# A change to a kernel

A Trainium2 kernel in raw Bass. Each change is traced through the code before it is run; then its result is given, and at the end why.

## The inputs

From the reference program:

~~~python
D_MODEL = 1024
BATCH = 1
SEQ = 128
DEPTH = 2
DEC_BATCH = 1
DEC_SEQ = 256
PAST_LEN = 128
GRID_W = 64
EPS = 1e-6
SSD_HEADS = 16
SSD_HEAD_DIM = 64
D_INNER = SSD_HEADS * SSD_HEAD_DIM
SSD_GROUPS = 2
HEADS_PER_GROUP = SSD_HEADS // SSD_GROUPS
SSD_STATE = 128
SSD_CONV = 3
SSD_CHUNK = 128
CONV_CH = D_INNER + 2 * SSD_GROUPS * SSD_STATE
MLA_HEADS = 16
Q_LORA = 384
KV_LORA = 256
QK_NOPE = 64
ROPE_DIM = 32
V_DIM = 64
ROPE_THETA = 10000.0
Q_BLOCK = 128
ATTN_SCALE = (QK_NOPE + ROPE_DIM) ** -0.5
FFT_GROUPS = 4
FFT_GROUP_W = 256
FFT_W = FFT_GROUPS * FFT_GROUP_W
D_FF = 2816
FFN_CONV = 3
N_BRANCH = 3
OFF_XBC = D_INNER
OFF_DT = OFF_XBC + CONV_CH
OFF_QD = OFF_DT + 2 * SSD_HEADS
OFF_KVD = OFF_QD + Q_LORA
OFF_FFT = OFF_KVD + KV_LORA + ROPE_DIM
IN_COLS = OFF_FFT + FFT_W
kernel_name = "hybrid_ssd_mla_fnet_diffusion_step"
~~~

The reference program's inputs, by name, type and shape:

~~~text
x_prompt: float32 [1, 128, 1024]
x_sample: float32 [1, 256, 1024]
cache_ckv: float32 [1, 2, 128, 256]
cache_kpe: float32 [1, 2, 128, 32]
state_ssm: float32 [1, 2, 2, 16, 64, 128]
c: float32 [1, 1024]
c_ctx: float32 [1024]
w_ada: float32 [2, 1024, 6144]
b_ada: float32 [2, 6144]
g_pre_mix: float32 [2, 1024]
g_post_mix: float32 [2, 1024]
g_pre_ffn: float32 [2, 1024]
g_post_ffn: float32 [2, 1024]
w_in: float32 [2, 1024, 4288]
w_gate: float32 [2, 1024, 3072]
b_gate: float32 [2, 3072]
w_o: float32 [2, 1024, 1024]
conv_ssd_w: float32 [2, 3, 1536]
conv_ssd_b: float32 [2, 1536]
dt_bias: float32 [2, 2, 16]
a_log: float32 [2, 2, 16]
d_skip: float32 [2, 16]
g_ssd_norm: float32 [2, 1024]
w_ssd_out: float32 [2, 1024, 1024]
g_q_norm: float32 [2, 384]
w_q_up: float32 [2, 384, 1536]
g_kv_norm: float32 [2, 256]
w_kv_up: float32 [2, 256, 2048]
w_mla_out: float32 [2, 1024, 1024]
w_fft_out: float32 [2, 1024, 1024]
w_up: float32 [2, 1024, 5632]
conv_ffn_w: float32 [2, 3, 5632]
conv_ffn_b: float32 [2, 5632]
w_down: float32 [2, 2816, 1024]
~~~

## The kernel

This version passes the check below. Parts that the changes do not touch are left out, as marked.

~~~python
from contextlib import ExitStack
import numpy as np
import concourse.bass as bass
from concourse import mybir
F32 = mybir.dt.float32
F32R = mybir.dt.float32r
BF16 = mybir.dt.bfloat16
ALU = mybir.AluOpType
ACT = mybir.ActivationFunctionType
AX = mybir.AxisListType
P = 128
LAYERS = 2
CTX, LAT, PAST = 128, 256, 128
T = CTX + LAT
KEYS = T + PAST
D = 1024
DB = D // P
# ... lines 18 to 22 left out
QL, KVL = 384, 256
QB, KVB = QL // P, KVL // P
XBC_B = 12
FF_B = 22
FF_H = FF_B // 2
# ... lines 28 to 31 left out
SEGS = ((0, CTX), (CTX, T))
CHUNKS = T // P
PROB = 3 * LAT + CTX
RING = 4
AHEAD = 2
STAGES = {}
TILES = 0
# ... lines 39 to 41 left out
    STAGES[_name] = (TILES, _count)
# ... lines 43 to 57 left out
for _name, _count in (("ident", 128), ("tri", 256), ("ones", 128), ("rope", T), ("dft_ch", 2 * 512),
# ... lines 59 to 62 left out
N_DFT = N_CONSTS - N_KEPT
class Signal:
    def __init__(self, sem, per_layer):
# ... lines 66 to 72 stand in the diff
    ctx = ExitStack()
    with ctx:
# ... lines 75 to 78 left out
        def signal(name, per_layer):
            return Signal(sem(name), per_layer)
# ... lines 81 to 89 left out
        coef = sb("coef", [P, 6, DB, 2])
        h_hi = sb("h_hi", [P, DB, T], F32R)
        h_lo = sb("h_lo", [P, DB, T], F32R)
        in_hi = sb("in_hi", [P, DB * T + KVB * KEYS + QB * T], F32R)
        in_lo = sb("in_lo", [P, DB * T + KVB * KEYS + QB * T], F32R)
        y_hi, y_lo = (v[:, 0:FF_H * T].rearrange("p (k n) -> p k n", k=FF_H) for v in (in_hi, in_lo))
        kvq_hi, kvq_lo = (v[:, DB * T:] for v in (in_hi, in_lo))
        wide = sb("wide", [P, DB, T])
        mix = sb("mix", [P, DB, T])
        root = sb("root", [P, T])
        rstd = sb("rstd", [P, T])
# ... lines 101 to 104 left out
        low = mix[:, 0:KVB + QB, :]
# ... lines 106 to 148 left out
        ps = ctx.enter_context(nc.psum_tensor("ps", [P, 8, 512], F32))
# ... lines 150 to 157 left out
        ones = const("ones")
# ... lines 159 to 166 left out
        q_lo = kvq_lo[:, KVB * KEYS:].rearrange("p (k n) -> p k n", k=QB)
# ... lines 168 to 172 left out
        used = signal("used", TILES)
        taken = signal("taken", TILES)
# ... lines 175 to 181 stand in the diff
        side_used = signal("side_used", SIDE)
# ... lines 183 to 189 stand in the diff
        kvq_hi_made = signal("kvq_hi_made", 5)
        kvq_lo_made = signal("kvq_lo_made", 5)
        y_value = signal("y_value", 2 * DB)
        y_hi_made = signal("y_hi_made", 4 * DB + FF_B)
        y_lo_made = signal("y_lo_made", 4 * DB + FF_B)
# ... lines 195 to 243 left out
        ch_made = signal("ch_made", CHUNKS * GROUPS)
        ch_taken = signal("ch_taken", CHUNKS * GROUPS)
# ... lines 246 to 254 stand in the diff
        mixed = signal("mixed", 1 + 2 * DB)
        dve_chain = signal("dve_chain", DVE_LINKS)
        act_chain = signal("act_chain", ACT_LINKS)
        def through(eng, stage, body):
            t, count = STAGES[stage]
            first, end = t, t + count
            while t % RING and t < end:
                body(t, t // RING, t % RING, t - first)
                t += 1
            turns = (end - t) // RING
            if turns > 1:
                with eng.Fori(0, turns) as r:
                    for j in range(RING):
                        body(r * RING + (t + j), r + t // RING, j, r * RING + (t + j - first))
                t += turns * RING
            while t < end:
                body(t, t // RING, t % RING, t - first)
# ... lines 272 to 277 stand in the diff
            settle(dve, dve_marks)
            return dve.engine_nop()
        def spread(ap, n):
            return ap.unsqueeze(2).broadcast_to([ap.shape[0], ap.shape[1], n])
        def repeat(ap, n):
            return ap.unsqueeze(1).broadcast_to([ap.shape[0], n, ap.shape[1]])
        def ssd(pe, L):
            for c in range(CHUNKS):
# ... lines 286 to 288 left out
                if c == 1:
                    pe.wait_ge(rows_out.sem, rows_out.at(L, 5))
# ... lines 291 to 306 left out
            pe.matmul(ps[:, 3, 96:192], ones, dts[:, 1, :], start=True, stop=True).then_inc(acum_sums.sem, 1)
# ... lines 308 to 337 left out
            def rows(u):
                c, g, d = UNITS[u]
                if u >= 2:
                    pe.wait_ge(decay_ready.sem, decay_ready.at(L, u - 1))
                for h in range(HALF):
                    bank = ps[:, 4 + 2 * (u % 2) + h // 4, :]
                    if h % 4 == 0:
                        pe.matmul(bank, ident_bf[:, :], repeat(far_bf[:, d, :], 4), start=True, stop=False)
                    at = c * 32 + d * 16 + g * HALF + h
                    for i in range(3):
                        m = pe.matmul(bank[:, h % 4 * P:(h % 4 + 1) * P],
                                      dta_parts[:, i, at:at + 1].broadcast_to([P, P]), tri_bf[:, d, :],
                                      start=False, stop=(h % 4 == 3 and i == 2))
                m.then_inc(rows_made.sem, 1)
# ... lines 352 to 367 left out
        def attention(pe, L, half, product, weights, tile_in):
            t0 = STAGES[f"heads{half}"][0]
            for i in range(4):
# ... lines 371 to 377 left out
                m.then_inc(used.sem, 1)
            for i in range(2):
# ... lines 380 to 384 left out
                m.then_inc(used.sem, 1)
            for i in range(2):
                t = t0 + 6 + i
                tile_in(L, t)
                for s in range(KEYS // P):
                    cols = slice(s * P, (s + 1) * P)
                    parts = []
# ... lines 392 to 395 left out
                m.then_inc(used.sem, 1)
# ... lines 397 to 447 left out
        def fourier(pe, L):
# ... lines 449 to 459 left out
            for b in range(DB):
                g, w = b // 2, (b % 2) * P
                if b >= 4:
                    pe.wait_ge(y_lo_made.sem, y_lo_made.at(L, 2 * DB + b - 3))
# ... lines 464 to 474 left out
        def up_stage(eng, half, body):
            t, count = STAGES[f"up{half}"]
            first, end = t, t + count
# ... lines 478 to 505 left out
        def lagged(eng, first, count, body):
            for t in range(first, first + RING):
                body(t, t // RING, t % RING, t - first)
            sub_stage(eng, first + RING, count - RING, lambda t, turn, j, k: body(t, turn, j, k + RING))
# ... lines 510 to 513 left out
        def gates(L, act, refill, stage, branch):
            def body(t, turn, j, k, i, is_gate):
                refill(L, t, turn, j)
                if is_gate:
                    act.wait_ge(taken.sem, taken.at(L, t + AHEAD))
                    act.activation(gate[:, :], ps[:, 2 * (j % 2), 0:T], ACT.Sigmoid,
                                   bias=param_at("b_gate", i + branch * DB, 1, 0)).then_inc(gate_made.sem, 1)
            pairs(act, stage, body)
        def pairs(eng, stage, body):
            t, count = STAGES[stage]
            first, end = t, t + count
# ... lines 525 to 536 left out
        def ssd_act(L, act, link):
# ... lines 538 to 552 left out
            for u, (c, g, d) in enumerate(UNITS):
# ... lines 554 to 558 left out
                for h in range(HALF):
                    at = c * 32 + d * 16 + g * HALF + h
                    m = act.activation(decay[:, u % 2 * HALF + h, :],
                                       ps[:, 4 + 2 * (u % 2) + h // 4, h % 4 * P:(h % 4 + 1) * P], ACT.Exp,
                                       bias=dts[:, 3, at:at + 1])
                m.then_inc(decay_ready.sem, 1)
        def attention_act(L, act, refill, half):
# ... lines 566 to 589 left out
            def max_row(h):
                act.wait_ge(max_turned.sem, max_turned.at(L, base + h + 1))
                act.activation(q_t[96:97, h, :], ps[96:97, 6, 0:T], ACT.Copy, scale=-1.0).then_inc(max_in.sem, 1)
# ... lines 593 to 606 left out
        def o_hi(L, b):
            nc.scalar.wait_ge(o_ready.sem, o_ready.at(L, 2 * b + 2))
            nc.scalar.activation(y_hi[:, b, :], wide[:, b, :], ACT.Copy).then_inc(y_hi_made.sem, 1)
        def y_los(L, n, value):
            dve = nc.vector
            for k in range(DB):
                dve.wait_ge(y_hi_made.sem, y_hi_made.at(L, n * DB + k + 1))
                dve.tensor_tensor(y_lo[:, k, :], value(k), y_hi[:, k, :].bitcast(F32), ALU.subtract)\
                   .then_inc(y_lo_made.sem, 1)
        def merge(L, stage, branch):
            dve = nc.vector
            def body(t, turn, j, k, i, is_gate):
# ... lines 619 to 621 left out
                if is_gate:
                    dve.wait_ge(gate_made.sem, gate_made.at(L, i + branch * DB + 1))
                    after(dve).then_inc(taken.sem, 1)
                    return
                dve.wait_ge(used.sem, used.at(L, t + 1))
                bank = ps[:, 2 * (j % 2), 0:T]
                if branch == 0:
                    dve.tensor_tensor(mix[:, i, :], gate[:, :], bank, ALU.mult).then_inc(taken.sem, 1)
                else:
                    dve.wait_ge(mixed.sem, mixed.at(L, i + (1 + (branch - 1) * DB)))
                    dve.tensor_tensor(gated[:, :], gate[:, :], bank, ALU.mult).then_inc(taken.sem, 1)
                    dve.wait_ge(taken.sem, taken.at(L, t + 1 + AHEAD))
                    dve.tensor_tensor(mix[:, i, :], mix[:, i, :], gated[:, :], ALU.add).then_inc(mixed.sem, 1)
            pairs(dve, stage, body)
            if branch == 0:
                after(dve).then_inc(mixed.sem, 1)
        def ssd_dve(L, dve, link):
# ... lines 639 to 732 left out
            for u, (c, g, d) in enumerate(UNITS):
                dve.wait_ge(decay_ready.sem, decay_ready.at(L, u + 1))
                buf = decay[:, u % 2 * HALF:(u % 2 + 1) * HALF, :]
                dve.tensor_tensor(buf, buf, repeat(cb[:, 2 * c + g, :], HALF), ALU.mult).then_inc(weighted.sem, 1)
# ... lines 737 to 743 left out
        def attention_dve(L, dve, link, split, tick_taken, half):
            t0 = STAGES[f"heads{half}"][0]
            for i in range(4):
# ... lines 747 to 755 left out
                dve.tensor_tensor(q_t[64:96, 2 * i:2 * i + 2, :], ps[64:96, b:b + 2, 0:T], repeat(rope[64:96, :], 2),
                                  ALU.mult).then_inc(q_rot.sem, 1)
                dve.wait_ge(q_rot.sem, q_rot.at(L, n + 2))
                tick_taken()
                dve.tensor_tensor(q_t[64:96, 2 * i:2 * i + 2, :], q_t[64:96, 2 * i:2 * i + 2, :], rot[64:96, :, :],
                                  ALU.add).then_inc(q_rot.sem, 1)
# ... lines 762 to 773 left out
            def o_lo(b):
                dve.wait_ge(y_hi_made.sem, y_hi_made.at(L, DB + b + 1))
                dve.tensor_tensor(y_lo[:, b, :], wide[:, b, :], y_hi[:, b, :].bitcast(F32), ALU.subtract)\
                   .then_inc(y_lo_made.sem, 1)
# ... lines 778 to 783 left out
            def normalise(h):
                dve.wait_ge(o_made.sem, o_made.at(L, base + h + 1))
                bank = ps[:, 4 + h % 2, 0:T]
# ... lines 787 to 808 left out
        def _(sp):
# ... lines 810 to 820 left out
        def _(pool):
# ... lines 822 to 824 left out
            def side_load(L, g):
                if g == 4:
                    pool.wait_ge(h_lo_made.sem, h_lo_made.at(L, DB))
# ... lines 828 to 841 left out
            with pool.Fori(0, LAYERS) as L:
# ... lines 843 to 858 left out
                pool.dma_start(o_ckv[L], ckv[:, :, 0:CTX]).then_inc(stored, 16)
# ... lines 860 to 871 left out
                settle(pool, pool_marks)
                pool.memset(v_tok[:, :, :, 1, :], 1.0).then_inc(kpe_spread.sem, 1)
                pool.wait_ge(kpe_spread.sem, kpe_spread.at(L, 2))
                settle(pool, pool_marks)
                pool.tensor_copy(k_t[64:96, :, :], repeat(kpe[64:96, :], HALF)).then_inc(kpe_spread.sem, 1)
                pool.wait_ge(o_made.sem, o_made.at(L, HEADS))
                settle(pool, pool_marks)
# ... lines 879 to 885 stand in the diff
            for j in range(AHEAD):
                pool.wait_ge(arrived[j].sem, 16 * (LAYERS * TURNS + 1))
        @block.tensor
        def _(pe):
            def product(out, blocks, first=True, last=True):
                for i, (ah, al, bh, bl) in enumerate(blocks):
                    start, stop = first and i == 0, last and i == len(blocks) - 1
                    pe.matmul(out, ah, bh, start=start, stop=False)
                    pe.matmul(out, ah, bl, start=False, stop=False)
                    m = pe.matmul(out, al, bh, start=False, stop=stop)
                return m
            def weights(j, k, n=P, at=None):
                lo = k * P if at is None else at
                return w_hi[:, j % AHEAD, lo:lo + n], w_lo[:, j % AHEAD, lo:lo + n]
            def tile_in(L, t):
                pe.wait_ge(lo_made.sem, lo_made.at(L, t + 1))
# ... lines 902 to 924 stand in the diff
                pe.wait_ge(side_in[g % 2].sem, side_in[g % 2].at(L, SIDE_ARRIVED[g]))
                for i in range(SIDE_TILES):
                    if g in (4, 5):
                        tile = side_three[g][:, i * 1024:(i + 1) * 1024] if i < 3 else side_last
                    else:
                        tile = side_slot[g % 2][:, i, :]
                    for kk in range(DB):
                        m = pe.matmul(ps[0:8, 5 + g % 2, 0:P], cond_pad[:, kk, 6 - 2 * i:14 - 2 * i],
                                      tile[:, kk * P:(kk + 1) * P], start=(i == 0 and kk == 0),
                                      stop=(i == SIDE_TILES - 1 and kk == DB - 1))
                m.then_inc(side_used.sem, 1)
            def columns(L, v):
                pe.wait_ge(rows_out.sem, rows_out.at(L, 2 * v + 2))
                if v:
                    pe.wait_ge(cols_taken.sem, cols_taken.at(L, v))
                for p in range(2):
                    m = pe.matmul(ps[:, 4, 8 * p:8 * p + 8], mod_rows[:, p, :], ident[0:8, 0:8], start=True, stop=True)
                m.then_inc(cols_made.sem, 1)
            pe.wait_ge(loaded, 48)
            pe.wait_ge(cond_ready, 2)
            pe.wait_ge(side_used.sem, 2)
# ... lines 946 to 1002 stand in the diff
                        pe.wait_ge(y_lo_made.sem, y_lo_made.at(L, 4 * DB + half * FF_H + 1 + k))
                        for b in range(DB):
                            wh, wl = weights(j, b)
                            m = product(ps[:, b, 0:T], [(wh, wl, y_hi[:, k, :], y_lo[:, k, :])],
                                        first=(k == 0), last=(k == FF_H - 1))
                        m.then_inc(used.sem, 1)
                    t0 = STAGES[f"down{half}"][0]
                    for k in range(FF_H):
# ... lines 1011 to 1018 stand in the diff
            def link(L, ins):
                steps[0] += 1
                ins.then_inc(act_chain.sem, 1)
                act.wait_ge(act_chain.sem, act_chain.at(L, steps[0]))
            def refill(L, t, turn, j):
                act.wait_ge(used.sem, used.at(L, t + 1))
                nxt = (j + AHEAD) % RING
                act.wait_ge(arrived[nxt].sem, arrived[nxt].at(L, 16 * (turn + (j + AHEAD) // RING + 1)))
                act.activation(w_hi[:, j % AHEAD, :], raw[:, nxt, :], ACT.Copy).then_inc(hi_made.sem, 1)
            def idle(L, stage):
                through(act, stage, lambda t, turn, j, k: refill(L, t, turn, j))
            def rows(L, g):
                act.wait_ge(side_used.sem, side_used.at(L, g + 3))
# ... lines 1032 to 1043 stand in the diff
            act.activation(cond_pad[:, :, 6:8], cond[:, :, :], ACT.Silu).then_inc(cond_ready, 1)
            for t in range(AHEAD):
                act.wait_ge(arrived[t].sem, 16)
# ... lines 1047 to 1058 stand in the diff
                       .then_inc(conv_mid.sem, 1)
                def xbc_silu(j, k):
                    act.wait_ge(conv_done.sem, conv_done.at(L, k + 1))
                    act.activation(xbc[:, k, :], conv[:, j % 2, :], ACT.Silu).then_inc(silu_done.sem, 1)
                def proj(t, turn, j, k):
                    refill(L, t, turn, j)
                    if not (isinstance(k, int) and k < 2):
# ... lines 1066 to 1069 left out
                t0 = STAGES["proj"][0]
                lagged(act, t0, XBC_B, proj)
                for k in range(XBC_B, 18):
                    t = t0 + k
                    refill(L, t, t // RING, t % RING)
                    if k == XBC_B:
                        xbc_silu(k - 1, k - 1)
                        bank = ps[:, 2 * (t % 2), :]
# ... lines 1078 to 1089 stand in the diff
                ssd_act(L, act, link)
# ... lines 1091 to 1104 stand in the diff
                def f_tile(t, turn, j, k):
                    refill(L, t, turn, j)
                    act.activation(wide[:, k, :], ps[:, 2 * (j % 2), 0:T], ACT.Copy).then_inc(f_ready.sem, 1)
                through(act, "f", f_tile)
                for i in range(CHUNKS * GROUPS):
                    act.wait_ge(ch_made.sem, ch_made.at(L, i + 1))
                    act.activation(f_ch[:, i // GROUPS, i % GROUPS, :], ps[:, 4 + i % 4, :], ACT.Copy)\
                       .then_inc(ch_taken.sem, 1)
                for b in range(DB):
# ... lines 1114 to 1137 stand in the diff
                        if a:
                            act.wait_ge(conv_done.sem, conv_done.at(L, k + (XBC_B + base + 1)))
                            act.activation(gate[:, :], conv[:, j % 2, :], ACT.Silu).then_inc(silu_done.sem, 1)
                        else:
                            act.wait_ge(ag_value.sem, ag_value.at(L, i + (half * FF_H + 1)))
                            act.activation(y_hi[:, i, :], gated[:, :], ACT.Copy).then_inc(y_hi_made.sem, 1)
                    def up(t, turn, j, k, a, i, half=half, base=base):
                        refill(L, t, turn, j)
                        first = isinstance(k, int)
                        if a and not (first and k < 2):
                            act.wait_ge(silu_done.sem, silu_done.at(L, i + (XBC_B + DB + half * FF_H)))
                        if not a and not (first and k < 2):
                            act.wait_ge(ag_value.sem, ag_value.at(L, i + half * FF_H))
                        centre(L, j, "ffn_w", "ffn_b", k + base)
                        if not (first and k == 0):
# ... lines 1153 to 1168 stand in the diff
            steps = [0]
            def link(L, ins):
                steps[0] += 1
                ins.then_inc(dve_chain.sem, 1)
                dve.wait_ge(dve_chain.sem, dve_chain.at(L, steps[0]))
# ... lines 1174 to 1177 left out
            def lo_part(out, value, hi):
                return dve.tensor_tensor(out, value, hi.bitcast(F32), ALU.subtract)
            def tick_taken():
                after(dve).then_inc(taken.sem, 1)
# ... lines 1182 to 1196 stand in the diff
                out = coef[:, 3 * which + (1, 0, 2)[kind], :, :]
                m = dve.tensor_tensor(out if kind == 0 else mod[:, :, :],
                                      ps[:, 4, 0:16].rearrange("p (k s) -> p k s", s=2),
                                      spread(param("b_ada", v * DB, DB), 2), ALU.add)
                m.then_inc(cols_taken.sem, 1)
                dve.wait_ge(cols_taken.sem, cols_taken.at(L, v + 1))
                if kind == 1:
                    link(L, dve.scalar_tensor_tensor(
                        out=out, in0=mod[:, :, :], scalar=1.0,
                        in1=spread(param(("g_pre_mix", "g_pre_ffn")[which], 0, DB), 2), op0=ALU.add, op1=ALU.mult))
                elif kind == 2:
# ... lines 1208 to 1220 stand in the diff
                for lo, hi in SEGS:
                    m = dve.scalar_tensor_tensor(out=buf[:, lo + 1:hi], in0=bank[:, lo:hi - 1],
                                                 scalar=param_at(w_name, k, 3, 0), in1=buf[:, lo + 1:hi],
                                                 op0=ALU.mult, op1=ALU.add)
                m.then_inc(conv_left.sem, 1)
                dve.wait_ge(conv_left.sem, conv_left.at(L, n + 1))
                for lo, hi in SEGS:
                    m = dve.scalar_tensor_tensor(out=buf[:, lo:hi - 1], in0=bank[:, lo + 1:hi],
# ... lines 1229 to 1237 left out
            for d in range(2):
                dve.tensor_copy(tri_bf[:, d, :], tri[d])
                dve.tensor_scalar(far_bf[:, d, :], tri[d], 1.0, 1e30, ALU.subtract, ALU.mult)
# ... lines 1241 to 1244 left out
                   .then_inc(lo_made.sem, 1)
            for _ in range(AHEAD):
# ... lines 1247 to 1259 stand in the diff
                    taps(L, k, j, "conv_w", k, None)
                t0 = STAGES["proj"][0]
# ... lines 1262 to 1266 left out
                bank = ps[:, 2 * (j % 2), :]
                dve.tensor_tensor(gated[64:96, :], bank[32:64, 0:T], rope[32:64, :], ALU.mult).then_inc(kpe_ready.sem, 1)
                dve.tensor_tensor(kpe[64:96, 0:T], bank[64:96, 0:T], rope[64:96, :], ALU.mult).then_inc(kpe_ready.sem, 1)
                dve.wait_ge(kpe_ready.sem, kpe_ready.at(L, 2))
                tick_taken()
                dve.tensor_tensor(kpe[64:96, 0:T], kpe[64:96, 0:T], gated[64:96, :], ALU.add).then_inc(kpe_ready.sem, 1)
                for k in range(KVB + QB):
# ... lines 1274 to 1276 left out
                    dve.wait_ge(used.sem, used.at(L, t + 1))
                    dve.tensor_copy(low[:, k, :], ps[:, 2 * (j % 2), 0:T]).then_inc(taken.sem, 1)
# ... lines 1279 to 1282 left out
                after(dve).then_inc(ckv_ready.sem, 1)
                for k in range(KVB):
                    after(dve).then_inc(kvq_value.sem, 1)
# ... lines 1286 to 1289 left out
                for k in range(QB):
                    dve.scalar_tensor_tensor(out=low[:, KVB + k, :], in0=low[:, KVB + k, :], scalar=param("g_q", k),
                                             in1=rstd[:, :], op0=ALU.mult, op1=ALU.mult).then_inc(kvq_value.sem, 1)
                for k in range(QB):
                    dve.wait_ge(kvq_hi_made.sem, kvq_hi_made.at(L, KVB + k + 1))
                    lo_part(q_lo[:, k, :], low[:, KVB + k, :], q_hi[:, k, :]).then_inc(kvq_lo_made.sem, 1)
                ssd_dve(L, dve, link)
                def z_tile(t, turn, j, k):
                    split(L, t, turn, j)
                    dve.wait_ge(silu_done.sem, silu_done.at(L, XBC_B + k + 1))
                    dve.tensor_tensor(wide[:, k, :], wide[:, k, :], conv[:, j % 2, :], ALU.mult).then_inc(y_value.sem, 1)
# ... lines 1301 to 1303 left out
                for k in range(DB):
                    dve.scalar_tensor_tensor(out=wide[:, k, :], in0=wide[:, k, :], scalar=param("g_ssd", k),
                                             in1=rstd[:, :], op0=ALU.mult, op1=ALU.mult).then_inc(y_value.sem, 1)
# ... lines 1307 to 1312 left out
                through(dve, "f", lambda t, turn, j, k: (split(L, t, turn, j),
# ... lines 1314 to 1316 left out
                merge(L, "out_fft", 2)
                y_los(L, 3, lambda k: mix[:, k, :])
                through(dve, "w_o", lambda t, turn, j, k: (split(L, t, turn, j),
                                                          dve.wait_ge(wo_ready.sem, wo_ready.at(L, k + 1)),
# ... lines 1321 to 1331 stand in the diff
                        dve.wait_ge(y_hi_made.sem, y_hi_made.at(L, i + (4 * DB + half * FF_H + 1)))
                        lo_part(y_lo[:, i, :], gated[:, :], y_hi[:, i, :]).then_inc(y_lo_made.sem, 1)
                    def up(t, turn, j, k, a, i, half=half):
                        split(L, t, turn, j)
                        taps(L, k + (XBC_B + half * FF_B), j, "ffn_w", k + half * FF_B, None)
                        if a:
                            if not (isinstance(i, int) and i == 0):
                                ag_lo(i - 1)
                        else:
                            if not (isinstance(i, int) and i == 0):
                                dve.wait_ge(y_lo_made.sem, y_lo_made.at(L, i + (4 * DB + half * FF_H)))
                            dve.wait_ge(silu_done.sem, silu_done.at(L, i + (XBC_B + DB + half * FF_H + 1)))
                            dve.tensor_tensor(gated[:, :], gate[:, :], conv[:, j % 2, :], ALU.mult)\
# ... lines 1345 to 1366 stand in the diff
    i = np.arange(n)
    angle = 2 * np.pi * ((i[:, None] * i[None, :]) % n) / n
    return np.cos(angle) * scale, np.sin(angle) * scale
# ... lines 1370 to 1374 left out
def constant_tables():
    out = np.zeros((P, N_CONSTS), np.float32)
    def put(name, value):
        at, n = CONSTS[name]
# ... lines 1379 to 1395 left out
    _, sign = rope_swap()
# ... lines 1397 to 1402 left out
def pack_weights(w):
    tiles = np.zeros((LAYERS * TILES, P, 1024), np.float32)
    swap, _ = rope_swap()
# ... lines 1406 to 1413 left out
        def cols(matrix, at, n=P):
# ... lines 1415 to 1433 left out
        for half in range(2):
# ... lines 1435 to 1451 left out
def pack_params(w):
    out = np.zeros((LAYERS, P, N_PARAMS), np.float32)
    def put(name, value):
        at, n = PARAMS[name]
        out[:, :, at:at + n] = value.transpose(1, 0, 2)
    def columns(v):
        return v.reshape(LAYERS, -1, P).transpose(2, 0, 1)
# ... lines 1459 to 1507 left out
~~~

## The check

Each version is built for the chip and then run in the instruction-level simulator with its race detector on. The run must end, and the outputs must be finite and agree with the reference within bounds. A version can fail by a data race, a semaphore race, a deadlock, NaN or inf, wrong values, a read of memory that it has not written, or a refusal by the build. The simulator fills memory that was never written with NaN and refuses most reads of bytes that still belong to an earlier tile.

## Change 1, to the kernel above

~~~diff
--- before.py
+++ after.py
@@ -66,7 +66,9 @@
         self.sem, self.per_layer = sem, per_layer
     def at(self, layer, n):
         return layer * self.per_layer + n
-DVE_LINKS = 61
+NORM_BLOCKS = (DB, KVB, QB, DB, DB, DB, DB)
+DOWN_ORDER = (7, 0, 1, 2, 3, 4, 5, 6)
+DVE_LINKS = 57
 ACT_LINKS = 0
 def build_program(nc, a_x, a_cond, a_state, a_ckv, a_kpe, a_params, a_consts, a_weights, a_ada,
                   o_x, o_ckv, o_kpe, o_state):
@@ -175,7 +177,7 @@
         ready = sem("ready")
         cond_ready = sem("cond_ready")
         pool_marks, pe_marks, dve_marks = sem("pool_marks"), sem("pe_marks"), sem("dve_marks")
-        squares = signal("squares", 7)
+        squares = signal("squares", sum(NORM_BLOCKS))
         sums = signal("sums", 7)
         roots = signal("roots", 7)
         side_in = [Signal(sem(f"side_in{i}"), 112) for i in range(2)]
@@ -183,7 +185,10 @@
         rows_out = signal("rows_out", SIDE)
         cols_made = signal("cols_made", SIDE // 2)
         cols_taken = signal("cols_taken", SIDE // 2)
+        cols_used = signal("cols_used", 2)
+        scaled_by = signal("scaled_by", 4 * DB)
         h_value = signal("h_value", 2 * DB)
+        h_latent = signal("h_latent", 2 * DB)
         h_hi_made = signal("h_hi_made", 2 * DB)
         h_lo_made = signal("h_lo_made", 2 * DB)
         kvq_value = signal("kvq_value", 5)
@@ -246,9 +251,10 @@
         pos_made = signal("pos_made", DB)
         wo_ready = signal("wo_ready", DB)
         down_made = signal("down_made", 2)
-        down_taken = signal("down_taken", 2)
-        x_ready = signal("x_ready", 1)
-        x_mid = signal("x_mid", 1)
+        down_taken = signal("down_taken", 1 + DB)
+        down_taken_act = signal("down_taken_act", 1)
+        x_ready = signal("x_ready", DB)
+        x_mid = signal("x_mid", DB)
         dt_abs = signal("dt_abs", 1)
         dt_exp = signal("dt_exp", 2)
         to_end = signal("to_end", 1)
@@ -272,6 +278,12 @@
                 t += 1
         def at_tile(slot, name="raw"):
             return raw[:, slot % RING, :]
+        def anew(eng, L):
+            number = eng.alloc_register()
+            eng.reg_mov(number, L)
+            return eng.snap(number, min_val=0, max_val=LAYERS - 1)
+        def squares_at(L, n, i):
+            return squares.at(L, sum(NORM_BLOCKS[:n - 1]) + i)
         def settle(eng, mark):
             eng.sem_inc(mark, 1)
         def after(dve):
@@ -879,7 +891,7 @@
                 pool.dma_start(dft, a_consts[:, N_KEPT:]).then_inc(dft_in.sem, 16)
                 for g in range(6, SIDE):
                     side_load(L, g)
-            pool.wait_ge(x_ready.sem, LAYERS * x_ready.per_layer)
+            pool.wait_ge(x_ready.sem, x_ready.at(LAYERS, DB))
             pool.dma_start(o_x, x[:, :, :]).then_inc(stored, 16)
             pool.wait_ge(stored, 16 * (2 * LAYERS + 1))
             pool.wait_ge(state_out.sem, LAYERS * 32)
@@ -902,23 +914,37 @@
                 pe.wait_ge(taken.sem, taken.at(L, t + 1))
             def bank(j):
                 return 2 * (j % AHEAD)
-            def project(L, stage, hi, lo, n=T):
+            def tile_product(t, j, hi, lo, parts=None):
+                for kk in range(DB):
+                    if parts:
+                        pe.wait_ge(parts[0].sem, parts[1] + kk)
+                    m = product(ps[:, bank(j), 0:T], [(*weights(j, kk), hi[:, kk, :], lo[:, kk, :])],
+                                first=(kk == 0), last=(kk == DB - 1))
+                m.then_inc(used.sem, 1)
+            def project(L, stage, hi, lo, parts=None, behind=None):
                 def body(t, turn, j, k):
                     tile_in(L, t)
-                    product(ps[:, bank(j), 0:n], [(*weights(j, kk), hi[:, kk, 0:n], lo[:, kk, 0:n])
-                                                  for kk in range(DB)]).then_inc(used.sem, 1)
-                through(pe, stage, body)
-            def norm_sum(L, n, blocks, sq):
-                pe.wait_ge(squares.sem, squares.at(L, n))
-                for kk in range(blocks):
-                    m = pe.matmul(ps[:, 7, 0:T], ones, sq[:, kk, :], start=(kk == 0), stop=(kk == blocks - 1))
-                m.then_inc(sums.sem, 1)
-            def out_project(L, stage):
+                    tile_product(t, j, hi, lo, parts if isinstance(k, int) and k == 0 else None)
+                    if behind:
+                        behind(k)
+                if parts and STAGES[stage][0] % RING == 0:
+                    lagged(pe, *STAGES[stage], body)
+                else:
+                    through(pe, stage, body)
+            def norm_sum(L, n, sq, order=None, only=None):
+                blocks = NORM_BLOCKS[n - 1]
+                order = order or range(blocks)
+                for i in range(blocks) if only is None else only:
+                    pe.wait_ge(squares.sem, squares_at(L, n, i + 1))
+                    m = pe.matmul(ps[:, 7, 0:T], ones, sq[:, order[i], :], start=(i == 0), stop=(i == blocks - 1))
+                    if i == blocks - 1:
+                        m.then_inc(sums.sem, 1)
+            def out_project(L, stage, branch):
                 def body(t, turn, j, k):
                     tile_in(L, t)
-                    hi, lo = (h_hi, h_lo) if j % 2 == 0 else (y_hi, y_lo)
-                    product(ps[:, bank(j), 0:T], [(*weights(j, kk), hi[:, kk, :], lo[:, kk, :])
-                                                  for kk in range(DB)]).then_inc(used.sem, 1)
+                    first = isinstance(k, int) and k == 1
+                    tile_product(t, j, *((h_hi, h_lo) if j % 2 == 0 else (y_hi, y_lo)),
+                                 (y_lo_made, y_lo_made.at(L, branch * DB + 1)) if first else None)
                 assert STAGES[stage][0] % 2 == 0
                 through(pe, stage, body)
             def side(L, g):
@@ -946,57 +972,49 @@
             with pe.Fori(0, LAYERS) as L:
                 side(L, 0)
                 side(L, 1)
-                norm_sum(L, 1, DB, wide)
+                norm_sum(L, 1, wide)
                 columns(L, 0)
                 side(L, 2)
                 side(L, 3)
                 columns(L, 1)
-                pe.wait_ge(h_lo_made.sem, h_lo_made.at(L, DB))
-                settle(pe, pe_marks)
-                project(L, "proj", h_hi, h_lo)
-                norm_sum(L, 2, KVB, mix[:, KVB + QB:, :])
+                project(L, "proj", h_hi, h_lo, (h_lo_made, h_lo_made.at(L, 1)))
+                norm_sum(L, 2, mix[:, KVB + QB:, :])
                 side(L, 4)
-                norm_sum(L, 3, QB, mix[:, KVB + QB:, :])
+                norm_sum(L, 3, mix[:, KVB + QB:, :])
                 ssd(pe, L)
                 pe.wait_ge(y_added.sem, y_added.at(L, 2 * CHUNKS - 1))
-                project(L, "z", h_hi, h_lo)
-                norm_sum(L, 4, DB, mix)
+                project(L, "z", h_hi, h_lo,
+                        behind=lambda k: norm_sum(L, 4, mix, only=(k - 2,)) if k >= 2 else None)
+                norm_sum(L, 4, mix, only=(DB - 2, DB - 1))
                 side(L, 5)
-                pe.wait_ge(y_lo_made.sem, y_lo_made.at(L, DB))
-                out_project(L, "out_ssd")
+                out_project(L, "out_ssd", 0)
                 columns(L, 2)
                 pe.wait_ge(cols_taken.sem, cols_taken.at(L, 3))
                 attention(pe, L, 0, product, weights, tile_in)
                 attention(pe, L, 1, product, weights, tile_in)
-                pe.wait_ge(y_lo_made.sem, y_lo_made.at(L, 2 * DB))
-                out_project(L, "out_mla")
+                out_project(L, "out_mla", 1)
                 project(L, "f", h_hi, h_lo)
                 fourier(pe, L)
-                pe.wait_ge(y_lo_made.sem, y_lo_made.at(L, 3 * DB))
-                out_project(L, "out_fft")
+                out_project(L, "out_fft", 2)
                 side(L, 6)
-                pe.wait_ge(y_lo_made.sem, y_lo_made.at(L, 4 * DB))
-                project(L, "w_o", y_hi, y_lo)
-                norm_sum(L, 5, DB, mix)
+                project(L, "w_o", y_hi, y_lo, (y_lo_made, y_lo_made.at(L, 3 * DB + 1)),
+                        behind=lambda k: norm_sum(L, 5, mix, only=(k - 1,)) if k else None)
+                norm_sum(L, 5, mix, only=(DB - 1,))
                 side(L, 7)
                 columns(L, 3)
                 side(L, 8)
-                norm_sum(L, 6, DB, mix)
+                norm_sum(L, 6, mix)
                 side(L, 9)
                 columns(L, 4)
-                pe.wait_ge(h_lo_made.sem, h_lo_made.at(L, 2 * DB))
                 for half in range(2):
                     if half:
                         pe.wait_ge(down_taken.sem, down_taken.at(L, 1))
-                        side(L, 11)
-                    project(L, f"up{half}", h_hi, h_lo)
+                        pe.wait_ge(down_taken_act.sem, down_taken_act.at(L, 1))
+                    project(L, f"up{half}", h_hi, h_lo, None if half else (h_lo_made, h_lo_made.at(L, DB + 1)))
+                    side(L, 10 + half)
+                    pe.wait_ge(rows_out.sem, rows_out.at(L, 11 + half))
                     if half == 0:
-                        side(L, 10)
                         pe.wait_ge(cols_taken.sem, cols_taken.at(L, 5))
-                        pe.wait_ge(rows_out.sem, rows_out.at(L, 11))
-                    else:
-                        columns(L, 5)
-                        pe.wait_ge(cols_taken.sem, cols_taken.at(L, 6))
                     pe.wait_ge(taken.sem, taken.at(L, STAGES[f"down{half}"][0] + AHEAD))
                     def down(t, turn, j, k, half=half):
                         pe.wait_ge(lo_made.sem, lo_made.at(L, t + 1))
@@ -1011,8 +1029,8 @@
                         down(t0 + k, (t0 + k) // RING, (t0 + k) % RING, k)
                     m = pe.matmul(ps[0:1, 7, 510:511], ones[:, 0:1], ones[:, 0:1], start=True, stop=True)
                     m.then_inc(down_made.sem, 1)
-                pe.wait_ge(down_taken.sem, down_taken.at(L, 2))
-                norm_sum(L, 7, DB, mix)
+                norm_sum(L, 7, mix, DOWN_ORDER)
+                columns(L, 5)
         @block.scalar
         def _(act):
             steps = [0]
@@ -1032,12 +1050,28 @@
                 if g >= 2:
                     act.wait_ge(cols_made.sem, cols_made.at(L, g // 2))
                 act.activation(mod_rows[:, g % 2, :], ps[0:8, 5 + g % 2, 0:P], ACT.Copy).then_inc(rows_out.sem, 1)
-            def norm(L, n, src, width, sq, groups=()):
+            def square(sq, src):
                 act.activation(sq, src, ACT.Square).then_inc(squares.sem, 1)
-                for g in groups:
-                    rows(L, g)
+            def norm(L, n, width):
                 act.wait_ge(sums.sem, sums.at(L, n))
-                act.activation(root[:, :], ps[:, 7, 0:T], ACT.Sqrt, scale=1.0 / width, bias=eps[:, 0:1]).then_inc(roots.sem, 1)
+                act.activation(root[:, :], ps[:, 7, 0:T], ACT.Sqrt, scale=1.0 / width, bias=eps[:, 0:1])\
+                   .then_inc(roots.sem, 1)
+            def modulate(L, which):
+                def hi(k):
+                    n = which * DB + k + 1
+                    act.wait_ge(h_value.sem, h_value.at(L, n))
+                    act.wait_ge(h_latent.sem, h_latent.at(L, n))
+                    act.activation(h_hi[:, k, :], wide[:, k, :], ACT.Copy).then_inc(h_hi_made.sem, 1)
+                for k in range(DB):
+                    act.wait_ge(scaled_by.sem, scaled_by.at(L, 2 * which * DB + k + 1))
+                    if k == 0:
+                        act.wait_ge(cols_used.sem, cols_used.at(L, which + 1))
+                    act.activation(wide[:, k, CTX:T], wide[:, k, CTX:T], ACT.Identity,
+                                   scale=coef[:, 3 * which, k, 1:2], bias=coef[:, 3 * which + 1, k, 1:2])\
+                       .then_inc(h_latent.sem, 1)
+                    if k:
+                        hi(k - 1)
+                hi(DB - 1)
             eps = stat[:, 63:64]
             act.wait_ge(loaded, 48)
             act.wait_ge(ready, 1)
@@ -1047,12 +1081,15 @@
                 act.activation(w_hi[:, t, :], raw[:, t, :], ACT.Copy).then_inc(hi_made.sem, 1)
             with act.Fori(0, LAYERS) as L:
                 act.wait_ge(params_in.sem, params_in.at(L, 16))
-                norm(L, 1, x[:, :, :], D, wide[:, :, :], (0, 1))
+                for k in range(DB):
+                    act.wait_ge(x_ready.sem, x_ready.at(L, k + 1))
+                    square(wide[:, k, :], x[:, k, :])
+                rows(L, 0)
+                rows(L, 1)
+                norm(L, 1, D)
                 rows(L, 2)
                 rows(L, 3)
-                for k in range(DB):
-                    act.wait_ge(h_value.sem, h_value.at(L, k + 1))
-                    act.activation(h_hi[:, k, :], wide[:, k, :], ACT.Copy).then_inc(h_hi_made.sem, 1)
+                modulate(L, 0)
                 def centre(L, j, w_name, b_name, k):
                     act.activation(conv[:, j % 2, :], ps[:, 2 * (j % 2), 0:T], ACT.Identity,
                                    scale=param_at(w_name, k, 3, 1), bias=param_at(b_name, k, 1, 0))\
@@ -1078,12 +1115,17 @@
                         act.activation(dt_t[:, :], bank[0:32, 0:T], ACT.Copy)
                         act.activation(kpe_raw[64:96, :], bank[64:96, 0:CTX], ACT.Copy).then_inc(misc_copied.sem, 1)
                 act.wait_ge(taken.sem, taken.at(L, t0 + 18 + AHEAD))
-                norm(L, 2, low[:, 0:KVB, :], KVL, mix[:, KVB + QB:KVB + QB + KVB, :])
+                for k in range(KVB):
+                    square(mix[:, KVB + QB + k, :], low[:, k, :])
+                norm(L, 2, KVL)
                 act.wait_ge(kvq_value.sem, kvq_value.at(L, 2))
                 act.wait_ge(cache_in.sem, cache_in.at(L, 32))
                 for k in range(KVB):
                     act.activation(ckv_hi[:, k, :], ckv[:, k, :], ACT.Copy).then_inc(kvq_hi_made.sem, 1)
-                norm(L, 3, low[:, KVB:, :], QL, mix[:, KVB + QB:, :], (4,))
+                for k in range(QB):
+                    square(mix[:, KVB + QB + k, :], low[:, KVB + k, :])
+                rows(L, 4)
+                norm(L, 3, QL)
                 act.wait_ge(kvq_value.sem, kvq_value.at(L, 5))
                 for k in range(QB):
                     act.activation(q_hi[:, k, :], low[:, KVB + k, :], ACT.Copy).then_inc(kvq_hi_made.sem, 1)
@@ -1091,14 +1133,20 @@
                 def z_tile(t, turn, j, k):
                     refill(L, t, turn, j)
                     act.activation(conv[:, j % 2, :], ps[:, 2 * (j % 2), 0:T], ACT.Silu).then_inc(silu_done.sem, 1)
+                    if k:
+                        z_square(k - 1)
+                def z_square(k):
+                    act.wait_ge(y_value.sem, y_value.at(L, k + 1))
+                    square(mix[:, k, :], wide[:, k, :])
                 through(act, "z", z_tile)
-                act.wait_ge(y_value.sem, y_value.at(L, DB))
-                norm(L, 4, wide[:, :, :], D, mix[:, :, :])
-                act.wait_ge(y_value.sem, y_value.at(L, 2 * DB))
+                z_square(DB - 1)
+                norm(L, 4, D)
                 for k in range(DB):
+                    act.wait_ge(y_value.sem, y_value.at(L, DB + k + 1))
                     act.activation(y_hi[:, k, :], wide[:, k, :], ACT.Copy).then_inc(y_hi_made.sem, 1)
                 rows(L, 5)
                 gates(L, act, refill, "out_ssd", 0)
+                L = anew(act, L)
                 attention_act(L, act, refill, 0)
                 attention_act(L, act, refill, 1)
                 gates(L, act, refill, "out_mla", 1)
@@ -1114,24 +1162,29 @@
                     act.wait_ge(pos_made.sem, pos_made.at(L, b + 1))
                     act.activation(y_hi[:, b, :], ps[:, 4 + b % 4, 0:T], ACT.Copy).then_inc(y_hi_made.sem, 1)
                 gates(L, act, refill, "out_fft", 2)
-                act.wait_ge(mixed.sem, mixed.at(L, 1 + 2 * DB))
                 for k in range(DB):
+                    act.wait_ge(mixed.sem, mixed.at(L, 1 + DB + k + 1))
+                    if k == 0:
+                        act.wait_ge(used.sem, used.at(L, STAGES["w_o"][0]))
                     act.activation(y_hi[:, k, :], mix[:, k, :], ACT.Copy).then_inc(y_hi_made.sem, 1)
                 rows(L, 6)
                 def wo_tile(t, turn, j, k):
                     refill(L, t, turn, j)
+                    if k == 0:
+                        act.wait_ge(y_lo_made.sem, y_lo_made.at(L, 4 * DB))
+                    square(mix[:, k, :], ps[:, 2 * (j % 2), 0:T])
                     act.activation(wide[:, k, :], ps[:, 2 * (j % 2), 0:T], ACT.Copy).then_inc(wo_ready.sem, 1)
                 through(act, "w_o", wo_tile)
-                act.wait_ge(wo_ready.sem, wo_ready.at(L, DB))
-                act.wait_ge(y_lo_made.sem, y_lo_made.at(L, 4 * DB))
-                norm(L, 5, wide[:, :, :], D, mix[:, :, :])
+                L = anew(act, L)
+                norm(L, 5, D)
                 rows(L, 7)
-                act.wait_ge(x_mid.sem, x_mid.at(L, 1))
-                norm(L, 6, x[:, :, :], D, mix[:, :, :], (8,))
+                for k in range(DB):
+                    act.wait_ge(x_mid.sem, x_mid.at(L, k + 1))
+                    square(mix[:, k, :], x[:, k, :])
+                rows(L, 8)
+                norm(L, 6, D)
                 rows(L, 9)
-                for k in range(DB):
-                    act.wait_ge(h_value.sem, h_value.at(L, DB + k + 1))
-                    act.activation(h_hi[:, k, :], wide[:, k, :], ACT.Copy).then_inc(h_hi_made.sem, 1)
+                modulate(L, 1)
                 for half in range(2):
                     base = half * FF_B
                     def finish(j, k, a, i, half=half, base=base):
@@ -1153,16 +1206,17 @@
                             finish(j + 1, k - 1, not a, i if not a else i - 1)
                     up_stage(act, half, up)
                     finish(STAGES[f"up{half}"][0] + FF_B - 1, FF_B - 1, False, FF_H - 1)
-                    if half == 0:
-                        rows(L, 10)
+                    rows(L, 10 + half)
                     t0 = STAGES[f"down{half}"][0]
                     for k in range(FF_H):
                         refill(L, t0 + k, (t0 + k) // RING, (t0 + k) % RING)
                     if half == 0:
-                        rows(L, 11)
-                act.wait_ge(down_taken.sem, down_taken.at(L, 2))
-                norm(L, 7, wide[:, :, :], D, mix[:, :, :])
-                act.wait_ge(x_ready.sem, x_ready.at(L, 1))
+                        act.wait_ge(down_made.sem, down_made.at(L, 1))
+                        act.activation(wide[:, 4:8, :], ps[:, 4:8, 0:T], ACT.Copy).then_inc(down_taken_act.sem, 1)
+                for i, b in enumerate(DOWN_ORDER):
+                    act.wait_ge(down_taken.sem, down_taken.at(L, i + 2))
+                    square(mix[:, b, :], wide[:, b, :])
+                norm(L, 7, D)
             assert steps[0] == ACT_LINKS, steps
         @block.vector
         def _(dve):
@@ -1182,15 +1236,23 @@
             def norm(L, n):
                 dve.wait_ge(roots.sem, roots.at(L, n))
                 link(L, dve.reciprocal(rstd[:, :], root[:, :]))
+            def times_rstd(n, k, src):
+                dve.tensor_tensor(wide[:, k, :], src[:, k, :], rstd[:, :], ALU.mult).then_inc(scaled_by.sem, 1)
             def modulate(L, which):
-                for k in range(DB):
-                    for s, (lo, hi) in enumerate(SEGS):
-                        m = dve.tensor_scalar(wide[:, k, lo:hi], wide[:, k, lo:hi], coef[:, 3 * which, k, s:s + 1],
-                                              coef[:, 3 * which + 1, k, s:s + 1], ALU.mult, ALU.add)
-                    m.then_inc(h_value.sem, 1)
-                for k in range(DB):
+                def lo(k):
                     dve.wait_ge(h_hi_made.sem, h_hi_made.at(L, which * DB + k + 1))
                     lo_part(h_lo[:, k, :], wide[:, k, :], h_hi[:, k, :]).then_inc(h_lo_made.sem, 1)
+                times_rstd(L, 0, x)
+                for k in range(DB):
+                    if k + 1 < DB:
+                        times_rstd(L, k + 1, x)
+                    dve.wait_ge(scaled_by.sem, scaled_by.at(L, 2 * which * DB + k + 1))
+                    dve.tensor_scalar(wide[:, k, 0:CTX], wide[:, k, 0:CTX], coef[:, 3 * which, k, 0:1],
+                                      coef[:, 3 * which + 1, k, 0:1], ALU.mult, ALU.add).then_inc(h_value.sem, 1)
+                    if k >= 2:
+                        lo(k - 2)
+                lo(DB - 2)
+                lo(DB - 1)
             def vector(L, v):
                 which, kind = v // 3, v % 3
                 dve.wait_ge(cols_made.sem, cols_made.at(L, v + 1))
@@ -1208,13 +1270,16 @@
                     link(L, dve.tensor_tensor(out, mod[:, :, :],
                                               spread(param(("g_post_mix", "g_post_ffn")[which], 0, DB), 2), ALU.mult))
             def residual(L, which, signal_):
-                link(L, dve.tensor_tensor(wide[:, :, :], wide[:, :, :], repeat(rstd[:, :], DB), ALU.mult))
+                times_rstd(L, 0, wide)
                 for k in range(DB):
+                    if k + 1 < DB:
+                        times_rstd(L, k + 1, wide)
+                    dve.wait_ge(scaled_by.sem, scaled_by.at(L, (2 * which + 1) * DB + k + 1))
                     for s, (lo, hi) in enumerate(SEGS):
                         m = dve.scalar_tensor_tensor(out=x[:, k, lo:hi], in0=wide[:, k, lo:hi],
                                                      scalar=coef[:, 3 * which + 2, k, s:s + 1], in1=x[:, k, lo:hi],
                                                      op0=ALU.mult, op1=ALU.add)
-                m.then_inc(signal_.sem, 1)
+                    m.then_inc(signal_.sem, 1)
             def taps(L, n, j, w_name, k, last):
                 dve.wait_ge(conv_mid.sem, conv_mid.at(L, n + 1))
                 bank, buf = ps[:, 2 * (j % 2), :], conv[:, j % 2, :]
@@ -1247,13 +1312,15 @@
                 tick_taken()
                 after(dve).then_inc(side_used.sem, 1)
             after(dve).then_inc(caches_free.sem, 1)
+            for _ in range(DB):
+                after(dve).then_inc(x_ready.sem, 1)
             with dve.Fori(0, LAYERS) as L:
                 dve.wait_ge(params_in.sem, params_in.at(L, 16))
                 settle(dve, dve_marks)
                 norm(L, 1)
-                link(L, dve.tensor_tensor(wide[:, :, :], x[:, :, :], repeat(rstd[:, :], DB), ALU.mult))
                 vector(L, 0)
                 vector(L, 1)
+                after(dve).then_inc(cols_used.sem, 1)
                 modulate(L, 0)
                 def conv_tile(t, turn, j, k):
                     split(L, t, turn, j)
@@ -1321,11 +1388,11 @@
                                                           tick_taken()))
                 norm(L, 5)
                 residual(L, 0, x_mid)
-                dve.wait_ge(x_mid.sem, x_mid.at(L, 1))
+                dve.wait_ge(x_mid.sem, x_mid.at(L, DB))
                 vector(L, 3)
                 norm(L, 6)
-                link(L, dve.tensor_tensor(wide[:, :, :], x[:, :, :], repeat(rstd[:, :], DB), ALU.mult))
                 vector(L, 4)
+                after(dve).then_inc(cols_used.sem, 1)
                 modulate(L, 1)
                 for half in range(2):
                     def ag_lo(i, half=half):
@@ -1345,22 +1412,24 @@
                                .then_inc(ag_value.sem, 1)
                     up_stage(dve, half, up)
                     ag_lo(FF_H - 1)
-                    if half:
-                        vector(L, 5)
                     t0 = STAGES[f"down{half}"][0]
                     for k in range(FF_H):
                         split(L, t0 + k, (t0 + k) // RING, (t0 + k) % RING)
                         tick_taken()
                     dve.wait_ge(down_made.sem, down_made.at(L, half + 1))
                     if half == 0:
-                        dve.tensor_copy(wide[:, :, :], ps[:, :, 0:T]).then_inc(down_taken.sem, 1)
+                        dve.tensor_copy(wide[:, 0:4, :], ps[:, 0:4, 0:T]).then_inc(down_taken.sem, 1)
                         dve.wait_ge(down_taken.sem, down_taken.at(L, 1))
+                        dve.wait_ge(down_taken_act.sem, down_taken_act.at(L, 1))
                     else:
-                        dve.tensor_tensor(wide[:, :, :], wide[:, :, :], ps[:, :, 0:T], ALU.add)\
-                           .then_inc(down_taken.sem, 1)
+                        for b in DOWN_ORDER:
+                            dve.tensor_tensor(wide[:, b, :], wide[:, b, :], ps[:, b, 0:T], ALU.add)\
+                               .then_inc(down_taken.sem, 1)
+                dve.wait_ge(down_taken.sem, down_taken.at(L, 1 + DB))
                 norm(L, 7)
+                vector(L, 5)
                 residual(L, 1, x_ready)
-                dve.wait_ge(x_ready.sem, x_ready.at(L, 1))
+                dve.wait_ge(x_ready.sem, x_ready.at(L, 2 * DB))
                 after(dve).then_inc(caches_free.sem, 1)
             assert steps[0] == DVE_LINKS, steps
 def dft(n, scale):
~~~

### Trace

1. Hunks in order.
- Constants: `NORM_BLOCKS` is (8,2,3,8,8,8,8), `DOWN_ORDER` starts at 7, `DVE_LINKS` goes 61 to 57.
- Signals: `squares` counts per block (45 a layer). `cols_used`, `scaled_by`, `h_latent` and `down_taken_act` are new. `down_taken` is 9 a layer; `x_ready` and `x_mid` are 8.
- Helpers `anew` and `squares_at`; Pool's wait on `x_ready` is now `x_ready.at(LAYERS, DB)`.
- PE: per-block waits through `parts`; `norm_sum` is split and put behind tiles of z and w_o (bank 7); side 11 and `columns(L, 5)` move.
- ACT: per-block squares; the latent half of the modulation; banks 4-7 of down0.
- DVE: scaling per block, context modulation, `down_taken` per bank, `vector(L, 5)` after norm 7.

2. Do the int tests on `k` ever skip the wait? Visible counts give proj 0-17, z 18-25, out_ssd 26-41, heads 42-57, out_mla 58, f 74, out_fft 82, w_o 98, up0 106, down0 128, up1 139, down1 161, with 172 tiles in all. Every out stage starts at 2 mod 4, so `through` unrolls k = 0 and 1 as ints, and the `k == 1` wait on `y_lo_made` is emitted. proj starts at 0 and takes `lagged`, where k = 0..3 are ints. up0 has 106 % 4 = 2, so k = 0 is an int.

3. z and w_o need int `k` throughout for `only=(k - 2,)`. z runs 18 and 19, then (26-20)//4 = 1 turn. `turns > 1` is false, so the rest unrolls; w_o likewise. z sums blocks 0..5 behind tiles 2..7 and then 6 and 7. w_o sums 0..6 and then 7. Each covers eight blocks once, with start at i = 0 only.

4. Could z hang? After tile k PE waits for square k-2. ACT issues that in tile k-1 after `y_value.at(L, k - 1)`, which DVE gives in its tile k-2. None of these needs a PE tile beyond k. For w_o, after tile k PE waits for square k-1, made in ACT's tile k-1. ACT's one extra wait, `y_lo_made.at(L, 4 * DB)`, is met by `y_los(L, 3, ...)`, issued before DVE's w_o. No cycle.

5. Bank 7 during z: block 0's matmul waits for the first square of norm 4. ACT issues it after `ssd_act` and after `y_value` 1, so after `ssd_dve`, and also after its own Sqrt 3 read. The projections use banks 0 and 2. The Trainium skill's PSUM page limits a `first_mm` clear to its own bank and quadrants, so the open sum in bank 7 survives the other starts.

6. mix: the z squares overwrite `low`. DVE's `lo_part` reads of `low` precede its z tiles in its strict FIFO, and ACT's `q_hi` copies precede too. Blocks 5-7 held norm 3 squares, read before `sums` 3. In w_o mix is overwritten only after all 32 `y_lo_made`. Aliases in left-out lines 101-104 cannot be judged.

7. `squares` counts: norms start at 0, 8, 10, 13, 21, 29 and 37, and ACT issues in that order. Norm 7's i-th square is block `DOWN_ORDER[i]`, and PE multiplies `sq[:, order[i], :]`. They match.

8. `x_ready`: eight increments before the loop. Layer 0 waits for 1..8 and residual 1 brings it to 16. DVE waits `at(0, 16)` = 16; layer 1 waits for 9..16, then 24. Pool waits for 2·8+8 = 24. `x_mid` reaches 8 per layer.

9. Modulation: `scaled_by` offsets are 0, 8, 16, 24 for modulate 0, residual 0, modulate 1, residual 1, in DVE's program order. At k = 0 DVE scales blocks 0 and 1, waits for 1, and writes columns 0:128; ACT writes 128:384, disjoint. ACT copies block k after both `h_value` and `h_latent`. DVE's `lo(k - 2)` at k = 2 needs hi(0), which ACT issues at its k = 1 once `scaled_by` is 2. At k = 7 `lo(5)` runs, then `lo(6)` and `lo(7)`. No hang.

10. coef on ACT: `cols_used` follows the chained write in `vector(L, 1)` or `vector(L, 4)`. Scale and bias are [128,1] SBUF operands, legal for an activation.

11. wide and x across layers: ACT's first square of block k waits for `8(L+1)+k+1`, given by block k's residual, the last reader of wide[k]. Residual reads come after norm 7's roots, hence after all of ACT's squares.

12. Early y_hi writes for w_o: block 0 waits for `mixed` 10 = 1+8+1, and `used` at 98 says out_fft's reads are over. Writes of y_lo follow `y_hi_made`. Branch 0 writes y_hi after norm 4, so after z.

13. out_mla and out_fft now start their gate tile before y_lo is complete. That tile writes bank 0 under `tile_in`. The Fourier copies printed use banks 4-7. The attention bodies are partly left out, so score readers of banks 0-3 cannot be checked line by line.

14. Down: half 0 splits banks 0-3 to DVE and 4-7 to ACT, with no shared bank. PE waits for both signals, and DVE waits for both before reusing wide. In half 1 block 7 goes first and brings `down_taken` to 2. ACT squares it, and only then does PE start in bank 7 while DVE reads banks 0-6. The total is 1+8 = 9.

15. Does side 11 after up1 disturb down1? It writes bank 6, and PE waits `rows_out.at(L, 12)` before down1. ACT's `rows(L, 11)` comes before its down refills and needs `cols_made` 5, from `columns(L, 4)`.

16. `columns(L, 5)` reads mod_rows and writes bank 4 after norm 7's sum, when every bank has been drained. Could `rows(L+1, 0)`, which has no `cols_made` wait, overwrite mod_rows first? ACT first waits for `x_ready` of residual 1, issued after `vector(L, 5)` waited for `cols_made` 6. The same chain keeps `columns(L+1, 0)` off bank 4: it waits for `rows_out`. `vector(L, 5)` reads params later than before; the reload guard is in left-out SP or Pool lines.

17. `root`: each Sqrt follows a DVE product made after the previous reciprocal. Links: two scalings before modulation and one in each of two residuals are gone, so 61-4 = 57. `anew` moves L to a register and snaps it, as a value must be; closures over L read the same number. Removing PE's `settle` drops an increment that no printed line waits for.

18. Weighing: no fault appears in the printed lines. The riskiest new access is the delayed `columns(L, 5)` read of mod_rows, closed by `act.wait_ge(x_ready.sem, x_ready.at(L, k + 1))`. The residual doubts are the unseen params reload and unseen mix aliases. The forecast is a pass.

Verdict before the run: it passes the check (chance of passing: 80 in 100).

### Result

The version passed the check.

## Why change 1 passed

A near version read memory that it had not written, or went out of bounds:

~~~text
RuntimeError: Attempt to read data for sbuf tensor h_hi (id: 16) accessed memory that's uninitialized
~~~

From that version to this one:

~~~diff
--- before.py
+++ after.py
@@ -279,4 +279,8 @@
         def at_tile(slot, name="raw"):
             return raw[:, slot % RING, :]
+        def anew(eng, L):
+            number = eng.alloc_register()
+            eng.reg_mov(number, L)
+            return eng.snap(number, min_val=0, max_val=LAYERS - 1)
         def squares_at(L, n, i):
             return squares.at(L, sum(NORM_BLOCKS[:n - 1]) + i)
@@ -924,5 +928,8 @@
                     if behind:
                         behind(k)
-                through(pe, stage, body)
+                if parts and STAGES[stage][0] % RING == 0:
+                    lagged(pe, *STAGES[stage], body)
+                else:
+                    through(pe, stage, body)
             def norm_sum(L, n, sq, order=None, only=None):
                 blocks = NORM_BLOCKS[n - 1]
@@ -1140,4 +1147,5 @@
                 rows(L, 5)
                 gates(L, act, refill, "out_ssd", 0)
+                L = anew(act, L)
                 attention_act(L, act, refill, 0)
                 attention_act(L, act, refill, 1)
@@ -1168,4 +1176,5 @@
                     act.activation(wide[:, k, :], ps[:, 2 * (j % 2), 0:T], ACT.Copy).then_inc(wo_ready.sem, 1)
                 through(act, "w_o", wo_tile)
+                L = anew(act, L)
                 norm(L, 5, D)
                 rows(L, 7)
~~~

PE's entry into proj is the weak place. In `project`, `tile_product` gets `parts` only when `isinstance(k, int) and k == 0`, and `through` passes a plain int only outside its `Fori`. Its 18 tiles give 4 turns, and the first trip runs inside `eng.Fori`, where `k` is an expression. The test is then false and `pe.wait_ge(parts[0].sem, parts[1] + kk)` is never emitted.

The near version took that path. The older stage-wide `h_lo_made` wait had been removed, so the first product could read `h_hi` before ACT wrote it. The message names `h_hi`; that this was the first proj product in layer 0 is likely.

Here `if parts and STAGES[stage][0] % RING == 0:` picks `lagged`, which calls the body for `range(first, first + RING)` with ints, so tile 0 waits for `h_lo_made` 1 to 8. Each low block follows its high block through `h_hi_made`. w_o and up0 start at 98 and 106, both 2 mod 4, so `through` unrolls their k = 0. The rule comes from the code; the message shows the effect of the missing wait.

The `anew` lines do not touch this read. Their removal alone was not run.

On a chip. No chip run of this version is shown, and a pass in the simulator leaves that open.

The trace in hindsight. Step 2 decided it: it asked whether the int test can skip the wait and closed it for proj with `lagged`, for up0 with the unrolled start. Recounted: 172 tiles, 45 squares a layer, 61 - 4 = 57 links, `x_ready` at 24 at the end. The stage counts in step 2 were inferred, since the table is left out. Steps 6, 13 and 16 left the mix aliases, the attention bank readers and the params reload open; the pass settles them for the simulator only.

To carry over. When a stage-wide wait is replaced by one emitted only if the loop index is a Python int, check for each stage start and count whether the helper unrolls that first trip or puts it in a runtime loop.
